# A change to a kernel

A Trainium2 kernel in Tile. Each change is traced through the code before it is run; then its result is given, and at the end why.

## The inputs

From the reference program:

~~~python
D_MODEL = 1024
BATCH = 1
SEQ = 256
DEPTH = 2
D_FF = 2816
NSA_HEADS = 8
NSA_GROUPS = 2
NSA_HPG = NSA_HEADS // NSA_GROUPS
NSA_DH = 64
CMP_BLOCK = 32
CMP_STRIDE = 16
CMP_HIDDEN = 256
SEL_BLOCK = 64
SEL_TOPN = 16
WINDOW = 512
Q_BLOCK = 64
GLA_HEADS = 4
GLA_DK = 128
GLA_DV = 256
GLA_RANK = 16
GLA_TAU = 16.0
GLA_CHUNK = 64
REL_BUCKETS = 32
REL_MAX_DIST = 1024
EPS = 1e-6
NEG = -1e30
W_IN_SPLITS = (
    NSA_HEADS * NSA_DH,
    6 * NSA_GROUPS * NSA_DH,
    3 * NSA_HEADS,
    GLA_HEADS * GLA_DK,
    GLA_HEADS * GLA_DK,
    GLA_HEADS * GLA_DV,
    GLA_RANK,
    GLA_HEADS * GLA_DV,
    2 * D_MODEL,
)
D_IN = sum(W_IN_SPLITS)
kernel_name = "hybrid_nsa_gla_macaron_t5bias"
_drawn_inputs = setup_inputs
def setup_inputs(seed: int = 0) -> dict:
    key = jax.random.key(seed)
    ks = jax.random.split(key, 32)
    f32 = jnp.float32
    L, D = DEPTH, D_MODEL
    def w(k, shape, fan_in):
        return jax.random.normal(k, shape, f32) * fan_in ** -0.5
    def gain(k, shape):
        return 1.0 + 0.05 * jax.random.normal(k, shape, f32)
    return {
        "x": jax.random.normal(ks[0], (BATCH, SEQ, D), f32),
        "rel_table": 0.2 * jax.random.normal(ks[1], (REL_BUCKETS, NSA_HEADS), f32),
        "ffn1_norm": gain(ks[2], (L, D)),
        "ffn1_w_gate": w(ks[3], (L, D, D_FF), D),
        "ffn1_w_up": w(ks[4], (L, D, D_FF), D),
        "ffn1_w_down": w(ks[5], (L, D_FF, D), D_FF),
        "mix_norm": gain(ks[6], (L, D)),
        "w_in": w(ks[7], (L, D, D_IN), D),
        "cmp_pos_k": 0.5 * jax.random.normal(ks[8], (L, CMP_BLOCK, NSA_DH), f32),
        "cmp_pos_v": 0.5 * jax.random.normal(ks[9], (L, CMP_BLOCK, NSA_DH), f32),
        "cmp_k_w1": w(ks[10], (L, CMP_BLOCK * NSA_DH, CMP_HIDDEN), CMP_BLOCK * NSA_DH),
        "cmp_k_w2": w(ks[11], (L, CMP_HIDDEN, NSA_DH), CMP_HIDDEN),
        "cmp_v_w1": w(ks[12], (L, CMP_BLOCK * NSA_DH, CMP_HIDDEN), CMP_BLOCK * NSA_DH),
        "cmp_v_w2": w(ks[13], (L, CMP_HIDDEN, NSA_DH), CMP_HIDDEN),
        "gla_a_w2": w(ks[14], (L, GLA_RANK, GLA_HEADS * GLA_DK), GLA_RANK),
        "gla_a_b": 0.1 * jax.random.normal(ks[15], (L, GLA_HEADS * GLA_DK), f32),
        "gla_out_norm": gain(ks[16], (L, GLA_HEADS * GLA_DV)),
        "w_branch_nsa": w(ks[17], (L, NSA_HEADS * NSA_DH, D), NSA_HEADS * NSA_DH),
        "w_branch_gla": w(ks[18], (L, GLA_HEADS * GLA_DV, D), GLA_HEADS * GLA_DV),
        "w_out": w(ks[19], (L, D, D), D),
        "ffn2_norm": gain(ks[20], (L, D)),
        "ffn2_w_gate": w(ks[21], (L, D, D_FF), D),
        "ffn2_w_up": w(ks[22], (L, D, D_FF), D),
        "ffn2_w_down": w(ks[23], (L, D_FF, D), D_FF),
        "final_norm": gain(ks[24], (D,)),
    }
def setup_inputs(seed=0):
    import zlib
    import numpy as np
    out = dict(_drawn_inputs(seed))
    spreads = {}
    factors = {'cmp_pos_k': 4.106, 'gla_a_b': 2.979}
    for name, (base, spread) in spreads.items():
        noise = np.random.default_rng([zlib.crc32(name.encode()), seed]).standard_normal(out[name].shape)
        drawn = base * np.exp(spread * noise) if base else spread * noise
        out[name] = __import__('jax').numpy.asarray(drawn.astype(out[name].dtype))
    for name, factor in factors.items():
        out[name] = (out[name] * factor).astype(out[name].dtype)
    return out
~~~

## The kernel

This version passes the check below. Parts that the changes do not touch are left out, as marked.

~~~python
import numpy as np
import concourse.bass as bass
import concourse.tile as tile
from concourse import mybir
F32 = mybir.dt.float32
F32R = mybir.dt.float32r
I32 = mybir.dt.int32
AF = mybir.ActivationFunctionType
OP = mybir.AluOpType
AX = mybir.AxisListType
PSUM = bass.MemoryType.PSUM
DRAM = bass.MemoryType.DRAM
P = 128
D = 1024
T = 256
L = 2
FF = 2816
NK = D // P
NFF = FF // P
H = 8
G = 2
DH = 64
NC = 15
HG = 4
DK = 128
DV = 256
EPS = 1e-6
NEG = -1e30
N_RAW = 3
N_SPLIT = 3
class Weights:
    def __init__(self, nc, pools, chunks):
        self.nc, self.pools, self.chunks = nc, pools, chunks
        self.raw, self.split = {}, {}
        self.n_load = self.n_take = 0
        self.at = (0, 0)
        self.n_prep = (-1, 1)
        self.cast_done = []
    def load(self, n):
        while self.n_load < min(n, len(self.chunks)):
            ap, rows, cols = self.chunks[self.n_load]
            t = self.pools["raw"].tile([P, 2048], F32, name=f"raw{self.n_load}", tag="raw")
            width = rows * cols
            if self.n_load < 3:
                half = width // 2
                for o, e in ((0, half // 2), (half // 2, half), (half, width)) if self.n_load == 1 else ((0, half), (half, width)):
                    self.nc.sync.dma_start(t[:, o:e], ap[:, o:e])
            else:
                self.nc.sync.dma_start(t[:, :width], ap)
            self.raw[self.n_load] = t
            self.n_load += 1
    def cast(self):
        c, part = self.at
        if c >= len(self.chunks):
            return
        self.load(c + 1)
        _, rows, cols = self.chunks[c]
        if part == 0:
            self.split[c] = tuple(
                self.pools["w"].tile([P, 2048], F32R, name=f"w{x}{c}", tag=f"w{x}") for x in "hl"
            )
        wh, wl = self.split[c]
        cut = (rows + 1) // 2 * cols
        s = slice(0, cut) if part == 0 else slice(cut, rows * cols)
        self.nc.scalar.activation(wh[:, s], self.raw[c][:, s], AF.Copy)
        self.cast_done.append((c, part, s))
        self.at = (c, 1) if part == 0 else (c + 1, 0)
    def prep(self):
        self.cast()
        if not self.cast_done:
            return
        c, part, s = self.cast_done.pop(0)
        wh, wl = self.split[c]
        self.nc.vector.tensor_sub(wl[:, s], self.raw[c][:, s], wh[:, s].bitcast(F32))
        self.n_prep = (c, part)
        if part == 1:
            del self.raw[c]
            self.load(c + 1 + N_RAW)
    def take(self):
        c = self.n_take
        self.n_take += 1
        while self.n_prep < (c, 1):
            self.prep()
        _, rows, cols = self.chunks[c]
        wh, wl = self.split.pop(c)
        return tuple(x[:, : rows * cols].rearrange("p (r c) -> p r c", c=cols) for x in (wh, wl))
class Trunk:
    def __init__(self, tc, a, out):
        self.tc, self.nc, self.a, self.out = tc, tc.nc, a, out
        self.pct = {}
    def bank(self, name, tag="sd"):
        return self.ps[tag].tile([P, 512], F32, name=name, tag=tag)
    def t4(self, name, dt=F32):
        return self.pt4.tile([P, 1024], dt, name=name, tag="t4")
    def t2(self, name, dt=F32):
        return self.pt2.tile([P, 512], dt, name=name, tag="t2")
    def small(self, shape, name, bufs=2):
        return self.psm.tile(shape, F32, name=f"{name}_{self.uid()}", tag=name, bufs=bufs)
    def mm3(self, out, lh, ll, rh, rl, first, last):
        mm = self.nc.tensor.matmul
        mm(out, lh, rh, start=first, stop=False, skip_group_check=True)
        mm(out, lh, rl, start=False, stop=False, skip_group_check=True)
        mm(out, ll, rh, start=False, stop=last, skip_group_check=True)
    def mm2(self, b, lh, ll, x, first, last):
        mm = self.nc.tensor.matmul
        mm(b, lh, x[2], start=first, stop=False, skip_group_check=True)
        mm(b[:, 0:T], ll, x[0], start=False, stop=last, skip_group_check=True)
    def mmt(self, b, x, tt, wh, wl, first, last):
        s = slice(tt * P, tt * P + P)
        self.mm3(b, x[0][:, s], x[1][:, s], wh, wl, first, last)
    def halves(self, o, b):
        self.nc.scalar.activation(o, b[:, T : 2 * T], AF.Copy)
        self.nc.vector.tensor_add(o, b[:, 0:T], o)
    def splits(self, name, n):
        out = []
        for i in range(0, n, 2):
            t = self.t4(f"{name}{i}_{self.uid()}", F32R)
            out += [(t[:, o : o + T], t[:, o + T : o + 2 * T], t[:, o : o + 2 * T]) for o in (0, 512)]
        return out
    def mm(self, out, l, r, first=True, last=True):
        self.nc.tensor.matmul(out, l, r, start=first, stop=last, skip_group_check=True)
    def post_x(self, j, gain):
        self.split_x(j, gain)
        self.square(j)
    def split_x(self, j, gain):
        nc = self.nc
        x = self.x[j]
        nc.scalar.activation(self.xh[j], x, AF.Copy, scale=gain)
        nc.vector.scalar_tensor_tensor(
            self.xl[j], x, gain, self.xh[j].bitcast(F32), op0=OP.mult, op1=OP.subtract
        )
    def square(self, j, own=False):
        sq = self.psq.tile([P, T], F32, name=f"sq{self.uid()}", tag="sq" if j else "acc")
        self.nc.scalar.activation(sq, self.x[j], AF.Square)
        if j == 0:
            self.acc = sq
        elif own:
            self.own = sq
        else:
            self.nc.vector.tensor_add(self.acc, self.acc, sq)
    def uid(self):
        self._uid = getattr(self, "_uid", 0) + 1
        return self._uid
    def stat(self):
        self.st = self.bank(f"st{self.uid()}")
        self.sums(self.acc, True, True)
    def sums(self, sq, first, last):
        for tt in range(2):
            self.mm(self.st[:, tt : tt + 1], sq[:, tt * P : tt * P + P], self.ones, first and tt == 0, last)
    def rstd_col(self):
        nc = self.nc
        ms = self.small([P, 2], "ms")
        nc.vector.tensor_scalar(ms, self.st[:, 0:2], 1.0 / D, EPS, op0=OP.mult, op1=OP.add)
        self.rs = self.small([P, 2], "rs")
        nc.gpsimd.tensor_tensor(self.rs, ms, self.mhalf[:, 0:2], op=OP.pow)
    def rstd_row(self):
        nc = self.nc
        b = self.bank(f"rb{self.uid()}")
        for tt in range(2):
            self.mm(b[:, tt * P : tt * P + P], self.rs[:, tt : tt + 1].to_broadcast([P, P]), self.ident)
        self.rbc = self.prb.tile([P, T], F32, name=f"rbc{self.uid()}", tag="rbc")
        nc.vector.tensor_copy(self.rbc, b[:, 0:T])
    def pair(self, ps, n0, n1, wh, wl, ks=range(NK)):
        for n in range(n0, n1):
            for k in ks:
                r = n * NK + k
                self.mm3(ps[:, n * T : n * T + T], wh[:, r], wl[:, r], self.xh[k], self.xl[k],
                         n == 0 and k == 0, k == NK - 1)
    def lead_pair(self, ps, wh, wl, stat=True):
        for k in range(NK - 1):
            for n in range(2):
                r = n * NK + k
                self.mm3(ps[:, n * T : n * T + T], wh[:, r], wl[:, r], self.xh[k], self.xl[k],
                         n == 0 and k == 0, False)
        k = NK - 1
        for n in range(2):
            r = n * NK + k
            self.mm3(ps[:, n * T : n * T + T], wh[:, r], wl[:, r], self.xh[k], self.xl[k], False, True)
        if stat:
            self.stat()
            self.rstd_col()
    def final_x(self, j):
        if j == 0:
            self.fin = [[self.bank(f"fin{t}{e}") for e in range(2)] for t in range(2)]
        xg = self.xg.pop(j)
        for tt in range(2):
            self.nc.tensor.transpose(self.fin[tt][j // 4][:, j % 4 * P : j % 4 * P + P], xg[:, tt * P : tt * P + P], self.ident)
    def ffn(self, l, f, next_gain, hook=None):
        nc, W = self.nc, self.W
        start = l == 0 and f == 0
        hs = []
        lows = []
        def gate(i, b):
            u = self.t2(f"u{self.uid()}")
            g = u[:, 0:T]
            self.halves(g, b)
            nc.vector.tensor_mul(g, g, self.rbc)
            nc.scalar.activation(g, g, AF.Silu)
            return u
        def gate2(u):
            nc.vector.tensor_mul(u[:, 0:T], u[:, 0:T], self.rbc)
        def up(i, u, b):
            if i % 2 == 0:
                hs.extend(self.splits("h", 2))
            h = u[:, T : 2 * T]
            self.halves(h, b)
            nc.vector.tensor_mul(h, u[:, 0:T], h)
            nc.scalar.activation(hs[i][0], h, AF.Copy)
            lows.append((hs[i][1], h, hs[i][0].bitcast(F32)))
        def low():
            nc.vector.tensor_sub(*lows.pop(0))
        wait = None
        for i in range(NFF):
            wh, wl = W.take()
            bs = [self.bank(f"ff{self.uid()}") for _ in range(2)]
            if i == 0:
                for k in range(NK):
                    for n in range(2):
                        r = n * NK + k
                        self.mm2(bs[n], wh[:, r], wl[:, r], self.xx[k], k == 0, k == NK - 1)
                if not start:
                    self.stat()
                    self.rstd_col()
                    W.prep()
                W.prep()
                wait = bs
                continue
            for k in range(NK):
                self.mm2(bs[0], wh[:, k], wl[:, k], self.xx[k], k == 0, k == NK - 1)
            if i == 1:
                if start:
                    self.stat()
                    self.rstd_col()
                    self.constants()
                else:
                    self.rstd_row()
                    u0 = gate(0, wait[0])
                    gate2(u0)
                    up(0, u0, wait[1])
            if not (i == 1 and start):
                u = gate(i, bs[0])
            W.prep()
            if not (i == 1 and start):
                gate2(u)
            for k in range(NK):
                self.mm2(bs[1], wh[:, NK + k], wl[:, NK + k], self.xx[k], k == 0, k == NK - 1)
            if i == 1 and start:
                self.rstd_row()
                u0 = gate(0, wait[0])
                W.prep()
                gate2(u0)
                up(0, u0, wait[1])
                u = gate(i, bs[0])
                W.prep()
                gate2(u)
                up(i, u, bs[1])
            else:
                up(i, u, bs[1])
                W.prep()
            low()
            if hook:
                hook(i)
        while lows:
            low()
        for j in range(NK):
            b = self.bank(f"dn{self.uid()}", "mm")
            for half in range(2):
                wh, wl = W.take()
                for r in range(11):
                    k = half * 11 + r
                    self.mmx(j, b, wh[:, r], wl[:, r], hs[k], k == 0, k == NFF - 1)
                if half == 0 or j < NK - 1:
                    W.prep()
                    W.prep()
                if next_gain is None and half == 0 and j > 0:
                    self.final_x(j - 1)
                    if j == NK - 1:
                        self.st = self.bank("stl")
                        self.sums(self.acc, True, False)
            self.add_half(j, b)
            if next_gain is None:
                self.square(j, own=j == NK - 1)
                xg = self.t2(f"xg{j}")[:, 0:T]
                nc.vector.tensor_scalar(xg, self.x[j], self.final[:, j : j + 1], None, op0=OP.mult)
                self.xg[j] = xg
            else:
                self.post_x(j, next_gain[:, j : j + 1])
        W.prep()
        W.prep()
    def mmx(self, j, b, lh, ll, x, first, last):
        if j < NK - 1:
            self.mm2(b, lh, ll, x, first, last)
        else:
            self.mm3(b[:, 0:T], lh, ll, x[0], x[1], first, last)
    def add_half(self, j, b):
        for s in (slice(0, T), slice(T, 2 * T))[: 2 if j < NK - 1 else 1]:
            self.nc.vector.scalar_tensor_tensor(self.x[j], b[:, s], 0.5, self.x[j], op0=OP.mult, op1=OP.add)
    def mixer(self, l, next_gain):
        nc, W = self.nc, self.W
        gens = []
        def slot():
            for g in list(gens):
                try:
                    next(g)
                except StopIteration:
                    gens.remove(g)
        def T_pair(evac):
            wh, wl = W.take()
            ps = self.bank(f"mm{self.uid()}", "mm")
            for n in range(2):
                self.pair(ps, n, n + 1, wh, wl, range(0, 4))
                slot()
                self.pair(ps, n, n + 1, wh, wl, range(4, 8))
                if n == 1:
                    evac(ps)
                W.prep()
                slot()
        def scaled(out, ps, c=None):
            i0 = ps.rearrange("p (n t) -> p n t", n=2)
            r = self.rbc.unsqueeze(1).broadcast_to([P, 2, T])
            if c is None:
                nc.vector.tensor_tensor(out, i0, r, op=OP.mult)
            else:
                nc.vector.scalar_tensor_tensor(out, i0, c, r, op0=OP.mult, op1=OP.mult)
        wh, wl = W.take()
        ps = self.bank(f"mm{self.uid()}", "mm")
        self.lead_pair(ps, wh, wl)
        for x in range(3, 8):
            self.load_w1(l, x // 4, x % 4)
        W.prep()
        W.prep()
        kvs = self.t4(f"kvs{l}")
        kk = kvs[:, 0:512].rearrange("p (b t) -> p b t", b=2)
# ... lines 334 to 338 left out
        gcmp = self.small([P, 2, 8], "gcmp", 1)
        vb_ps = [self.bank(f"vg{self.uid()}") for _ in range(2)]
        for half in range(2):
            wh, wl = W.take()
            for tt in range(2):
                for r in range(4):
                    k = half * 4 + r
                    s = slice(tt * P, tt * P + P)
                    self.mm3(vb_ps[tt][:, 0:296], self.xh[k][:, s], self.xl[k][:, s], wh[:, r], wl[:, r],
                             k == 0, k == NK - 1)
            if half == 0:
                self.rstd_row()
                kc = self.t2(f"kc{l}")
                scaled(kc.rearrange("p (n t) -> p n t", n=2), ps)
                def cmp():
                    yield from self.compress(l, kc)
                    while not q_done:
                        yield
                    self.pct[l] = yield from self.cmp_probs(l, q, gcmp)
                q_done = []
                gens.append(cmp())
                rs2 = self.small([P, 2], "rs2")
                nc.vector.tensor_scalar(rs2, self.rs, 0.5, None, op0=OP.mult)
            W.prep()
            W.prep()
            slot()
        for tt in range(2):
            rc = self.rs[:, tt : tt + 1]
            b = vb_ps[tt]
            nc.vector.tensor_scalar(vs[:, tt], b[:, 0:256], rc, None, op0=OP.mult)
            nc.vector.tensor_scalar(alr[:, tt], b[:, 280:296], rc, None, op0=OP.mult)
            nc.scalar.activation(gth[:, tt], b[:, 256:280], AF.Tanh, scale=rs2[:, tt : tt + 1])
        for tt in range(2):
            g4 = gth[:, tt].rearrange("p (g i b) -> p b i g", g=2, i=4)
            for b in range(2):
                nc.vector.tensor_scalar(gat[:, b, :, :, 1 - tt], g4[:, b + 1], 1.0, None, op0=OP.add)
            nc.vector.tensor_scalar(
                gcmp[:, 1 - tt], gth[:, tt].rearrange("p (h b) -> p b h", b=3)[:, 0], 1.0, None, op0=OP.add
            )
        gla = {}
        qs = [self.t4(f"qs{g}{l}", F32R).rearrange("p (i t) -> p i t", i=4) for g in range(2)]
        kh = self.t4(f"kh{l}", F32R).rearrange("p (g b t) -> p g b t", g=2, b=2)
        kl = self.t4(f"kl{l}", F32R).rearrange("p (g b t) -> p g b t", g=2, b=2)
        hi = [slice(0, 64), slice(64, 128)]
        def k_evac(ps):
            scaled(kk, ps)
            nc.gpsimd.memset(kl.rearrange("p g b t -> p (g b t)").bitcast(F32), 0.0)
            for g in range(2):
                for r in (hi[g], hi[1 - g]):
                    nc.scalar.activation(kh[r, g], kk[hi[g]], AF.Copy)
            def later():
                yield
                for g in range(2):
                    nc.vector.tensor_sub(kl[hi[g], g], kk[hi[g]], kh[hi[g], g].bitcast(F32))
            gens.append(later())
        def q_evac(i):
            def go(ps):
                o = q[:, i : i + 2]
                scaled(o, ps, DH ** -0.5)
                for g in range(2):
                    nc.scalar.activation(qs[g][hi[g], i : i + 2], o[hi[g]], AF.Copy)
                def later():
                    yield
                    for g in range(2):
                        nc.vector.tensor_sub(qs[g][hi[1 - g], i : i + 2], o[hi[g]], qs[g][hi[g], i : i + 2].bitcast(F32))
                gens.append(later())
            return go
        T_pair(k_evac)
        T_pair(q_evac(0))
        T_pair(q_evac(2))
        q_done.append(True)
        self.oa = self.splits("oa", 4)
        vb = [self.t4(f"vb{tt}{l}") for tt in range(2)]
        rt = [self.t4(f"rt{tt}{l}") for tt in range(2)]
        self.ob = []
        qr = self.t4(f"qr{l}")
        kr = self.t4(f"kr{l}")
        def side():
            yield
            yield
            yield
            yield from self.attend(l, q, qs, kh, kl, vs, gat, gcmp)
            yield from self.gla_gates(l, alr, gla)
            yield from self.gla_mid(l, qr, kr, gla)
            yield from self.gla_out(l, qr, vb, rt, rs2, gla)
        gens.append(side())
        for t in (qr, kr):
            t3 = t.rearrange("p (h t) -> p h t", h=4)
            c = DK ** -0.5 if t is qr else None
            for i in range(2):
                T_pair(lambda ps: scaled(t3[:, 2 * i : 2 * i + 2], ps, c))
        def block(evac):
            bs = [self.bank(f"mm{self.uid()}", "mm") for _ in range(2)]
            for half in range(2):
                wh, wl = W.take()
                for tt in range(2):
                    rest = None
                    for r in range(4):
                        k = half * 4 + r
                        self.mmt(bs[tt], self.xx[k], tt, wh[:, r], wl[:, r], k == 0, k == NK - 1)
                        if r == 1:
                            slot()
                    if half == 1:
                        rest = evac(tt, bs[tt])
                    W.prep()
                    if rest:
                        rest()
                    slot()
        def v_evac(n):
            def go(tt, b):
                nc.scalar.activation(vb[tt][:, n * 512 : n * 512 + 512], b, AF.Copy, scale=self.rs[:, tt : tt + 1])
            return go
        def r_evac(n):
            def go(tt, b):
                th = self.t2(f"rth{self.uid()}")
                nc.scalar.activation(th, b, AF.Tanh, scale=rs2[:, tt : tt + 1])
                o = rt[tt][:, n * 512 : n * 512 + 512]
                return lambda: nc.vector.scalar_tensor_tensor(o, th, 1.0, b, op0=OP.add, op1=OP.mult)
            return go
        for n in range(2):
            block(v_evac(n))
        for n in range(2):
            block(r_evac(n))
        gm = []
        for n in range(2):
            gm.append([self.t4(f"gm{n}{tt}{l}") for tt in range(2)])
            for e in range(2):
                block(lambda tt, b: nc.scalar.activation(
                    gm[n][tt][:, e * 512 : e * 512 + 512], b, AF.Tanh, scale=rs2[:, tt : tt + 1]) and None)
        while gens:
            slot()
        y = []
        def gated(n, e, tt, b, o, c=slice(0, 512)):
            g = gm[n][tt][:, e * 512 + c.start : e * 512 + c.stop]
            nc.vector.scalar_tensor_tensor(o[:, c], g, 1.0, b[:, c], op0=OP.add, op1=OP.mult)
        def turn(u, tt, yb, qs=(0, 1)):
            for q in qs:
                for i in range(2):
                    c = (2 * q + i) * P
                    nc.tensor.transpose(yb[q][:, i * T + tt * P : i * T + tt * P + P], u[:, c : c + P], self.ident)
        def parts(t, bank, tokens):
            t4 = t.rearrange("p (n x t) -> p n x t", n=2, x=2)
            o, lo = t4[:, :, 0, tokens], t4[:, :, 1, tokens]
            b = bank.rearrange("p (n t) -> p n t", n=2)[:, :, tokens]
            nc.scalar.activation(o, b, AF.Copy)
            nc.vector.tensor_sub(lo, b, o.bitcast(F32))
        all_t, halves = slice(0, T), (slice(0, P), slice(P, T))
        pending = []
        for e in range(2):
            b0 = [self.bank(f"mg{self.uid()}", "mm") for _ in range(2)]
            b1 = [self.bank(f"mg{self.uid()}") for _ in range(2)]
            u = [self.t2(f"ym{self.uid()}") for _ in range(2)]
            v = [self.t2(f"yn{self.uid()}") for _ in range(2)]
            ys = [self.t4(f"y{e}{q}{l}", F32R) for q in range(2)]
            for t in ys:
                y += [(t[:, o : o + T], t[:, o + T : o + 2 * T], t[:, o : o + 2 * T]) for o in (0, 512)]
            for c in range(3):
                wh, wl = W.take()
                for tt in range(2):
                    b = b1[tt] if c else b0[tt]
                    for r in range(4):
                        x = self.oa[r] if c == 0 else self.ob[4 * c - 4 + r]
                        self.mmt(b, x, tt, wh[:, r], wl[:, r], c < 2 and r == 0, c != 1 and r == 3)
                    if c == 0:
                        gated(0, e, tt, b, u[tt])
                    while pending:
                        pending.pop(0)()
                    if c == 2 and tt == 0:
                        yb = [self.bank(f"yt{self.uid()}") for _ in range(2)]
                        gated(1, e, 0, b, v[0])
                        nc.vector.tensor_add(u[0], u[0], v[0])
                        def first(u=u, yb=yb, ys=ys, e=e):
                            turn(u[0], 0, yb)
                            if e == 1:
                                for q in range(2):
                                    parts(ys[q], yb[q], halves[0])
                        pending.append(first)
                    elif c == 2 and e == 0:
                        gated(1, e, 1, b, v[1])
                        nc.vector.tensor_add(u[1], u[1], v[1])
                        def second(u=u, yb=yb, ys=ys):
                            turn(u[1], 1, yb)
                            for q in range(2):
                                parts(ys[q], yb[q], all_t)
                        pending.append(second)
                    elif c == 2:
                        for q in range(2):
                            s = slice(q * T, q * T + T)
                            gated(1, e, 1, b, v[1], s)
                            nc.vector.tensor_add(u[1][:, s], u[1][:, s], v[1][:, s])
                    W.prep()
        wh, wl = W.take()
        bs = [self.bank(f"wo{self.uid()}", "mm") for _ in range(2)]
        for q in range(2):
            for n in range(2):
                for k in range(4 * q, 4 * q + 4):
                    self.mm2(bs[n], wh[:, n * NK + k], wl[:, n * NK + k], y[k], k == 0, k == NK - 1)
                if q == 0:
                    turn(u[1], 1, yb, (n,))
                    parts(ys[n], yb[n], halves[1])
                else:
                    self.add_half(n, bs[n])
                    W.prep()
                    self.post_x(n, next_gain[:, n : n + 1])
        for i in range(1, 4):
            wh, wl = W.take()
            for n in range(2):
                j = 2 * i + n
                b = self.bank(f"wo{self.uid()}", "mm")
                for k in range(NK):
                    self.mmx(j, b, wh[:, n * NK + k], wl[:, n * NK + k], y[k], k == 0, k == NK - 1)
                self.add_half(j, b)
                if j < NK - 1:
                    W.prep()
                self.post_x(j, next_gain[:, j : j + 1])
        W.prep()
    def load_w1(self, l, kv, i):
        t = self.t4(f"w1_{l}{kv}{i}")
        self.nc.gpsimd.dma_start(t, self.a["w1"][l, kv, :, i * 1024 : i * 1024 + 1024])
        self.w1[l, kv, i] = t.rearrange("p (j n) -> p j n", n=256)
    def compress(self, l, kc):
        nc = self.nc
        kt = self.t4(f"kt{l}").rearrange("p (v g t) -> p v g t", v=2, g=2)
        bl = self.t4(f"bl{l}").rearrange("p (v j m) -> p v j m", v=2, m=32)
        for v in range(2):
            for g in range(2):
                rows = slice(64 * g, 64 * g + 64)
                nc.scalar.activation(kt[0:64, v, g, :], kc[rows, v * T : v * T + T], AF.Copy)
                nc.scalar.activation(kt[64:128, v, g, 0 : T - 1], kc[rows, v * T + 1 : v * T + T], AF.Copy)
            yield
        for v in range(2):
            nc.vector.memset(bl[:, v, :, 30:32], 0.0)
            for g in range(2):
                k3 = kt[:, v, g, :].rearrange("p (a r) -> p r a", r=16)
                for half in range(2):
                    nc.vector.tensor_tensor(
                        bl[:, v, 8 * half : 8 * half + 8, g * NC : g * NC + NC],
                        k3[:, 0:16:2, half : half + NC],
                        self.pos[:, l, v, 8 * half : 8 * half + 8].unsqueeze(2).broadcast_to([P, 8, NC]),
                        op=OP.add,
                    )
            yield
# ... lines 581 to 591 left out
        h4 = self.t2(f"h4{l}")
        nc.scalar.activation(h4, hb, AF.Copy)
        yield
        yield
        yield
        ht = self.bank(f"ht{l}")
        for v in range(2):
            for e in range(2):
                n = v * 2 + e
                self.mm(ht[:, n * 32 : n * 32 + 32], h4[:, v * 256 + e * P : v * 256 + e * P + P], self.sel)
        th = self.small([P, 128], "cth", 1)
        sl = self.small([P, 4, 32], "csl", 1)
        nc.scalar.activation(th, ht[:, 0:128], AF.Tanh, scale=0.5)
        yield
        nc.vector.scalar_tensor_tensor(sl.rearrange("p n m -> p (n m)"), th, 1.0, ht[:, 0:128], op0=OP.add, op1=OP.mult)
        yield
        yield
# ... lines 609 to 614 left out
        for g in range(2):
            for e in range(2):
                self.mm(vbk[0:NC, 64 * g : 64 * g + 64], sl[:, 2 + e, g * NC : g * NC + NC], self.w2[:, l, 1, e, :],
                        e == 0 and g == 0, e == 1)
        self.kcm = self.small([P, 2 * NC], "kcm", 1)
        vcm = self.small([16, P], "vcm", 1)
        nc.vector.memset(self.kcm, 0.0)
        for g in range(2):
            rows = slice(64 * g, 64 * g + 64)
            nc.scalar.activation(self.kcm[rows, g * NC : g * NC + NC], kb[rows, 0:NC], AF.Copy, scale=0.5)
        nc.scalar.activation(vcm[0:NC, :], vbk[0:NC, 0:P], AF.Copy, scale=0.5)
        yield
        yield
        rp = self.bank(f"rp{l}")
        self.mm(rp[0:120, 0:P], self.rep[0:NC, :], vcm[0:NC, :])
        self.vblk = self.psm.tile([P, 512], F32, name=f"vblk{l}", tag="vblk", bufs=1)
        nc.vector.tensor_tensor(
            self.vblk[0:120, :].rearrange("p (i g d) -> p i g d", i=4, g=2),
            rp[0:120, 0:P].rearrange("p (g d) -> p g d", g=2).unsqueeze(1).broadcast_to([120, 4, 2, 64]),
            self.bdm[0:120, :].rearrange("p (i g) -> p i g", i=4).unsqueeze(3).broadcast_to([120, 4, 2, 64]),
            op=OP.mult,
        )
    def gla_gates(self, l, alr, out):
        nc = self.nc
        tp = self.bank(f"at{l}")
        for tt in range(2):
            nc.tensor.transpose(tp[0:16, tt * P : tt * P + P], alr[:, tt, :], self.ident)
        at = self.at3
        for r in (0, 64):
            nc.scalar.activation(at[r : r + 16], tp[0:16, 0:T], AF.Copy)
        nc.vector.tensor_sub(at[32:48], tp[0:16, 0:T], at[0:16].bitcast(F32))
        yield
        yield
        yield
        A, B = self.t4(f"ga{l}"), self.t4(f"gb{l}")
        for i in range(2):
# ... lines 651 to 658 left out
            yield
        halves = [slice(x, x + 512) for x in (0, 512)]
        for f, kw in ((AF.Abs, {}), (AF.Exp, dict(scale=-1.0)), (AF.Ln, dict(bias=self.ones[:, 0:1]))):
            for s in halves:
                nc.scalar.activation(B[:, s], A[:, s] if f == AF.Abs else B[:, s], f, **kw)
            yield
        yield
        C, E = self.t4(f"gc{l}"), self.t4(f"ge{l}")
        for x, s in enumerate(halves):
            nc.vector.scalar_tensor_tensor(A[:, s], A[:, s], 0.0, B[:, s], op0=OP.min, op1=OP.subtract)
            for h in (2 * x, 2 * x + 1):
                sh = slice(h * T, h * T + T)
                nc.vector.tensor_tensor_scan(B[:, sh], self.smask, A[:, sh], initial=0.0, op0=OP.mult, op1=OP.add)
            yield
            nc.scalar.activation(C[:, s], B[:, s], AF.Exp, scale=1.0 / 16)
            nc.scalar.activation(A[:, s], B[:, s], AF.Exp, scale=-1.0 / 16)
            b3 = B[:, s].rearrange("p (c t) -> p c t", t=64)
            nc.vector.tensor_tensor(E[:, s].rearrange("p (c t) -> p c t", t=64), b3[:, :, 63:64].broadcast_to([P, 8, 64]), b3,
# ... lines 677 to 690 left out
        for tt in range(2):
# ... lines 692 to 700 left out
        for tt in range(2):
# ... lines 702 to 709 left out
    def gla_out(self, l, qd, vb, rt, rs2, g):
# ... lines 711 to 713 left out
        def state(h):
            S = self.t4(f"S{h}{l}")
# ... lines 716 to 726 left out
        def outs(h):
            S = states.pop(h)
# ... lines 729 to 768 left out
        def low(lows):
            for o, b, gain, oh in lows:
                nc.vector.scalar_tensor_tensor(o, b, gain, oh, op0=OP.mult, op1=OP.subtract)
        def head(h):
            state(h)
            yield
            yield
            on = yield from outs(h)
            yield
            yield
            lo = back(h, on)
            yield
            low(lo)
# ... lines 782 to 792 left out
    def attend(self, l, q, qs, kh, kl, vs, gat, gcmp):
        nc = self.nc
        nxt = {}
        def scores(i, b):
            def biased(L, mx, g, x, src):
                h = 4 * g + i
                s, bias = ((slice(0, 256), self.bias[:, h, :]), (slice(256, 384), self.bias[:, h, P:T]))[x]
                nc.vector.tensor_tensor_reduce(L[:, s], src, bias, scale=1.0, scalar=-3e38, op0=OP.add, op1=OP.max,
                                               accum_out=mx[:, 2 * g + x : 2 * g + x + 1])
            S = []
# ... lines 803 to 826 left out
        def exps(Ls, nm):
            sm = self.small([P, 4], "sm", 3)
            for g in range(2):
                for x, s in enumerate((slice(0, 256), slice(256, 384))):
                    n = slice(2 * g + x, 2 * g + x + 1)
                    nc.scalar.activation(Ls[g][:, s], Ls[g][:, s], AF.Exp, bias=nm[:, n], accum_out=sm[:, n])
            return sm
        def scale(i, b, Ls, sm):
            rc = self.small([P, 4], "rc", 3)
            nc.vector.reciprocal(rc, sm)
            nc.vector.scalar_tensor_tensor(rc, rc, 0.5, gat[:, b, i].rearrange("p g t -> p (g t)"), op0=OP.mult, op1=OP.mult)
            for g in range(2):
                nc.vector.tensor_scalar(Ls[g][:, 0:256], Ls[g][:, 0:256], rc[:, 2 * g : 2 * g + 1], None, op0=OP.mult)
                nc.vector.tensor_scalar(Ls[g][:, 256:384], Ls[g][:, 256:384], rc[:, 2 * g + 1 : 2 * g + 2], None, op0=OP.mult)
        def turn(Ls):
            pts = []
            for g in range(2):
                tb = self.bank(f"pt{self.uid()}")
                nc.tensor.transpose(tb[:, 0:P], Ls[g][:, 256:384], self.ident)
                nc.tensor.transpose(tb[:, P:T], Ls[g][:, 0:P], self.ident)
                nc.tensor.transpose(tb[:, T : T + P], Ls[g][:, P:T], self.ident)
                pt = self.t2(f"PT{self.uid()}")
                nc.scalar.activation(pt[:, 0:384], tb[:, 0:384], AF.Copy)
                pts.append(pt)
            return pts
        def values(i, b, pts, O):
            for g in range(2):
                o = O[64 * g : 64 * g + 64]
                v = slice(b * P + 64 * g, b * P + 64 * g + 64)
                self.mm(o[:, 0:T], vs[:, 0, v], pts[g][:, 0:T], b == 0, False)
                self.mm(o[:, P:T], vs[:, 1, v], pts[g][:, T : T + P], False, False)
        units = [(i, b) for i in range(4) for b in range(2)]
        live = {}
        O = None
        last = None
        for n in range(len(units) + 2):
            if n >= 2:
                i, b = units[n - 2]
                if b == 0:
                    O = self.bank(f"O{i}{l}")
# ... lines 867 to 899 left out
        for x, tt in enumerate((1, 0)):
# ... lines 901 to 928 left out
        for x, tt in ((1, 0), (0, 1)):
# ... lines 930 to 934 left out
    def go(self):
        from contextlib import ExitStack
        nc, tc, a = self.nc, self.tc, self.a
        with ExitStack() as st:
            pool = lambda n, b, **k: st.enter_context(tc.tile_pool(name=n, bufs=b, **k))
# ... lines 940 to 951 left out
                def ffn_chunks(f):
                    for i in range(NFF):
                        chunks.append((a["gu"][l, f, i], 16, P))
                    for i in range(16):
                        chunks.append((a["wd"][l, f, i], 11, P))
# ... lines 957 to 964 left out
            self.xs = cp.tile([P, NK, T], F32, name="xs")
            self.x = [self.xs[:, j, :] for j in range(NK)]
            xs = [cp.tile([P, 2 * T], F32R, name=f"xs{j}") for j in range(NK)]
# ... lines 968 to 971 left out
            sm = cp.tile([P, 80], F32, name="sm")
            first = pools["raw"].tile([P, 2048], F32, name="raw0", tag="raw")
# ... lines 974 to 992 left out
            cst = cp.tile([P, 544], F32, name="cst")
# ... lines 994 to 1001 left out
            self.ones = cp.tile([P, 1], F32, name="ones")
            self.mhalf = cp.tile([P, 8], F32, name="mhalf")
            nc.vector.memset(self.ones, 1.0)
            nc.vector.memset(self.mhalf, -0.5)
            w0 = W.split[0] = tuple(pools["w"].tile([P, 2048], F32R, name=f"w{x}0", tag=f"w{x}") for x in "hl")
# ... lines 1007 to 1011 left out
            w1 = W.split[1] = tuple(pools["w"].tile([P, 2048], F32R, name=f"w{x}1", tag=f"w{x}") for x in "hl")
# ... lines 1013 to 1020 left out
            def constants():
                nc.gpsimd.dma_start(cst[:, 128:544], a["cst"][:, 128:544])
                self.cmask = cp.tile([P, P], I32, name="cmask")
                nc.gpsimd.dma_start(self.cmask, a["cmask"])
                self.pos = cp.tile([P, L, 2, 16], F32, name="pos")
                nc.gpsimd.dma_start(self.pos, a["pos"])
                self.w2 = cp.tile([P, L, 2, 2, 64], F32, name="w2")
                nc.gpsimd.dma_start(self.w2, a["w2"])
                self.aw3 = cp.tile([80, L, 512], F32R, name="aw3")
                self.at3 = cp.tile([80, T], F32R, name="at3")
# ... lines 1031 to 1036 left out
                rel = self.rel = cp.tile([33, 8], F32, name="rel")
# ... lines 1038 to 1040 left out
                self.bias = cp.tile([P, H, T], F32, name="bias")
                self.att = [cp.tile([P, 512], F32, name=f"att{i}") for i in range(2)]
# ... lines 1043 to 1048 left out
            self.acc = self.psq.tile([P, T], F32, name="acc0", tag="acc")
            nc.vector.tensor_add(self.acc, sq[0][:, 0:256], sq[0][:, 256:512])
            W.prep()
            def bias_hook(i):
                if i == 5:
# ... lines 1054 to 1057 left out
                    self.f1 = dr.tile([8, 383], F32, name="f1")
                    nc.gpsimd.dma_start(self.f1, fs[0:8, 0:383])
                if 7 <= i < 19 and i % 3 == 1:
                    x = i // 3 - 2
                    f1 = self.f1[2 * x : 2 * x + 2, :]
                    fd = dr.tile([2, P, 383], F32, name=f"fd{x}")
# ... lines 1064 to 1072 left out
                def hook(i, l=l):
                    if l == 0:
                        bias_hook(i)
                    if i == NFF - 1:
                        for x in range(3):
                            self.load_w1(l, 0, x)
# ... lines 1079 to 1093 left out
def _bucket(n):
    exact = 16
    nf = np.maximum(n, 1).astype(np.float32)
    r = np.log(nf / np.float32(exact)) / np.float32(np.log(1024 / exact)) * np.float32(32 - exact)
    return np.where(n < exact, n, np.minimum(exact + r.astype(np.int32), 31))
# ... lines 1099 to 1118 left out
    tiles = lambda w: w.reshape(w.shape[0] // P, P, -1)
# ... lines 1120 to 1141 left out
    wt, vg, wr, wb, wo = [], [], [], [], []
# ... lines 1143 to 1159 left out
def kernel(**inputs):
    import concourse.bacc as _bacc
    from concourse.bass_utils import run_bass_kernel_spmd as _run
    arrays = _layout(inputs)
    nc = _bacc.Bacc("TRN2", target_bir_lowering=False, num_devices=1)
    aps = {k: nc.dram_tensor(f"in_{k}", x.shape, mybir.dt.from_np(x.dtype), kind="ExternalInput").ap() for k, x in arrays.items()}
    out = nc.dram_tensor("out", (2, P, D), F32, kind="ExternalOutput").ap()
    with tile.TileContext(nc) as tc:
        Trunk(tc, aps, out).go()
    r = _run(nc, [{f"in_{k}": x for k, x in arrays.items()}], core_ids=[0])
    o = r.results[0]["out"]
    return o.reshape(1, T, D)
~~~

## The check

Each version is built for the chip and then run in the instruction-level simulator with its race detector on. The run must end, and the outputs must be finite and agree with the reference within bounds. A version can fail by a data race, a semaphore race, a deadlock, NaN or inf, wrong values, a read of memory that it has not written, or a refusal by the build. The simulator fills memory that was never written with NaN and refuses most reads of bytes that still belong to an earlier tile. Tile gives a tile its slot at its first write; tiles of one tag take their slots in the order in which the code first writes them, while other ready work may be reordered; a deadlock over slots is found when the kernel is built.

## Change 1, to the kernel above

~~~diff
--- before.py
+++ after.py
@@ -105,9 +105,19 @@
         mm = self.nc.tensor.matmul
         mm(b, lh, x[2], start=first, stop=False, skip_group_check=True)
         mm(b[:, 0:T], ll, x[0], start=False, stop=last, skip_group_check=True)
-    def mmt(self, b, x, tt, wh, wl, first, last):
+    def mm22(self, b, lh, ll, xs, first):
+        mm = self.nc.tensor.matmul
+        for k in range(2):
+            mm(b, lh[:, k], xs[k][2], start=first and k == 0, stop=False, skip_group_check=True)
+        for k in range(2):
+            mm(b[:, 0:T], ll[:, k], xs[k][0], start=False, stop=False, skip_group_check=True)
+    def mmt(self, b, xs, tt, wh, wl, first, last, order="A0 B0 C0 A1 B1 C1"):
         s = slice(tt * P, tt * P + P)
-        self.mm3(b, x[0][:, s], x[1][:, s], wh, wl, first, last)
+        ops = order.split()
+        for n, (o, k) in enumerate(ops):
+            k = int(k)
+            self.nc.tensor.matmul(b, xs[k][1 if o == "C" else 0][:, s], wl[:, k] if o == "B" else wh[:, k],
+                                  start=first and n == 0, stop=last and n == len(ops) - 1, skip_group_check=True)
     def halves(self, o, b):
         self.nc.scalar.activation(o, b[:, T : 2 * T], AF.Copy)
         self.nc.vector.tensor_add(o, b[:, 0:T], o)
@@ -266,9 +276,12 @@
             b = self.bank(f"dn{self.uid()}", "mm")
             for half in range(2):
                 wh, wl = W.take()
-                for r in range(11):
+                last = j == NK - 1 and half == 1
+                if not last:
+                    self.mm22(b, wh[:, 0:2], wl[:, 0:2], hs[11 * half : 11 * half + 2], half == 0)
+                for r in range(0 if last else 2, 11):
                     k = half * 11 + r
-                    self.mmx(j, b, wh[:, r], wl[:, r], hs[k], k == 0, k == NFF - 1)
+                    self.mmx(last, b, wh[:, r], wl[:, r], hs[k], False, k == NFF - 1)
                 if half == 0 or j < NK - 1:
                     W.prep()
                     W.prep()
@@ -277,7 +290,9 @@
                     if j == NK - 1:
                         self.st = self.bank("stl")
                         self.sums(self.acc, True, False)
-            self.add_half(j, b)
+                if j == NK - 1 and half == 0:
+                    self.add_half(j, b, (1,))
+            self.add_half(j, b, (0,) if j == NK - 1 else (1, 0))
             if next_gain is None:
                 self.square(j, own=j == NK - 1)
                 xg = self.t2(f"xg{j}")[:, 0:T]
@@ -287,13 +302,14 @@
                 self.post_x(j, next_gain[:, j : j + 1])
         W.prep()
         W.prep()
-    def mmx(self, j, b, lh, ll, x, first, last):
-        if j < NK - 1:
+    def mmx(self, tail, b, lh, ll, x, first, last):
+        if not tail:
             self.mm2(b, lh, ll, x, first, last)
         else:
             self.mm3(b[:, 0:T], lh, ll, x[0], x[1], first, last)
-    def add_half(self, j, b):
-        for s in (slice(0, T), slice(T, 2 * T))[: 2 if j < NK - 1 else 1]:
+    def add_half(self, j, b, parts=(1, 0)):
+        for p in parts:
+            s = slice(p * T, p * T + T)
             self.nc.vector.scalar_tensor_tensor(self.x[j], b[:, s], 0.5, self.x[j], op0=OP.mult, op1=OP.add)
     def mixer(self, l, next_gain):
         nc, W = self.nc, self.W
@@ -427,16 +443,16 @@
             c = DK ** -0.5 if t is qr else None
             for i in range(2):
                 T_pair(lambda ps: scaled(t3[:, 2 * i : 2 * i + 2], ps, c))
-        def block(evac):
+        def block(evac, order="A0 B0 C0 A1 B1 C1"):
             bs = [self.bank(f"mm{self.uid()}", "mm") for _ in range(2)]
             for half in range(2):
                 wh, wl = W.take()
                 for tt in range(2):
                     rest = None
-                    for r in range(4):
+                    for r in (0, 2):
                         k = half * 4 + r
-                        self.mmt(bs[tt], self.xx[k], tt, wh[:, r], wl[:, r], k == 0, k == NK - 1)
-                        if r == 1:
+                        self.mmt(bs[tt], self.xx[k : k + 2], tt, wh[:, r : r + 2], wl[:, r : r + 2], k == 0, k == NK - 2, order)
+                        if r == 0:
                             slot()
                     if half == 1:
                         rest = evac(tt, bs[tt])
@@ -451,9 +467,10 @@
         def r_evac(n):
             def go(tt, b):
                 th = self.t2(f"rth{self.uid()}")
+                o = rt[tt][:, n * 512 : n * 512 + 512]
                 nc.scalar.activation(th, b, AF.Tanh, scale=rs2[:, tt : tt + 1])
-                o = rt[tt][:, n * 512 : n * 512 + 512]
-                return lambda: nc.vector.scalar_tensor_tensor(o, th, 1.0, b, op0=OP.add, op1=OP.mult)
+                nc.scalar.activation(o, b, AF.Copy)
+                return lambda: nc.vector.scalar_tensor_tensor(o, th, 1.0, o, op0=OP.add, op1=OP.mult)
             return go
         for n in range(2):
             block(v_evac(n))
@@ -464,7 +481,8 @@
             gm.append([self.t4(f"gm{n}{tt}{l}") for tt in range(2)])
             for e in range(2):
                 block(lambda tt, b: nc.scalar.activation(
-                    gm[n][tt][:, e * 512 : e * 512 + 512], b, AF.Tanh, scale=rs2[:, tt : tt + 1]) and None)
+                    gm[n][tt][:, e * 512 : e * 512 + 512], b, AF.Tanh, scale=rs2[:, tt : tt + 1]) and None,
+                    (("A0 C0 B0 A1 C1 B1", "A0 A1 B0 B1 C0 C1"), ("C0 A0 B0 C1 A1 B1", "A0 B0 A1 B1 C0 C1"))[l][n])
         while gens:
             slot()
         y = []
@@ -496,9 +514,9 @@
                 wh, wl = W.take()
                 for tt in range(2):
                     b = b1[tt] if c else b0[tt]
-                    for r in range(4):
-                        x = self.oa[r] if c == 0 else self.ob[4 * c - 4 + r]
-                        self.mmt(b, x, tt, wh[:, r], wl[:, r], c < 2 and r == 0, c != 1 and r == 3)
+                    xs = self.oa if c == 0 else self.ob[4 * c - 4 : 4 * c]
+                    for r in (0, 2):
+                        self.mmt(b, xs[r : r + 2], tt, wh[:, r : r + 2], wl[:, r : r + 2], c < 2 and r == 0, c != 1 and r == 2)
                     if c == 0:
                         gated(0, e, tt, b, u[tt])
                     while pending:
@@ -527,27 +545,37 @@
                             gated(1, e, 1, b, v[1], s)
                             nc.vector.tensor_add(u[1][:, s], u[1][:, s], v[1][:, s])
                     W.prep()
-        wh, wl = W.take()
-        bs = [self.bank(f"wo{self.uid()}", "mm") for _ in range(2)]
-        for q in range(2):
-            for n in range(2):
-                for k in range(4 * q, 4 * q + 4):
-                    self.mm2(bs[n], wh[:, n * NK + k], wl[:, n * NK + k], y[k], k == 0, k == NK - 1)
-                if q == 0:
-                    turn(u[1], 1, yb, (n,))
-                    parts(ys[n], yb[n], halves[1])
-                else:
-                    self.add_half(n, bs[n])
-                    W.prep()
-                    self.post_x(n, next_gain[:, n : n + 1])
-        for i in range(1, 4):
+                    if e == 1 and c == 0 and tt == 1:
+                        W.prep()
+        ws = [W.take() for _ in range(2)]
+        bs = [self.bank(f"wo{self.uid()}", "sd" if j < 2 else "mm") for j in range(4)]
+        def out(j, ks):
+            wh, wl = ws[j // 2]
+            for k in ks:
+                r = j % 2 * NK + k
+                self.mm2(bs[j], wh[:, r], wl[:, r], y[k], k == 0, k == NK - 1)
+        for j in range(4):
+            out(j, range(4))
+            if j == 2:
+                turn(u[1], 1, yb)
+                for q in range(2):
+                    parts(ys[q], yb[q], halves[1])
+        for j in range(4):
+            out(j, range(4, NK))
+            self.add_half(j, bs[j])
+            if j:
+                W.prep()
+            self.post_x(j, next_gain[:, j : j + 1])
+        for i in range(2, 4):
             wh, wl = W.take()
             for n in range(2):
                 j = 2 * i + n
                 b = self.bank(f"wo{self.uid()}", "mm")
                 for k in range(NK):
-                    self.mmx(j, b, wh[:, n * NK + k], wl[:, n * NK + k], y[k], k == 0, k == NK - 1)
-                self.add_half(j, b)
+                    self.mmx(j == NK - 1 and k > 3, b, wh[:, n * NK + k], wl[:, n * NK + k], y[k], k == 0, k == NK - 1)
+                    if j == NK - 1 and k == 3:
+                        self.add_half(j, b, (1,))
+                self.add_half(j, b, (0,) if j == NK - 1 else (1, 0))
                 if j < NK - 1:
                     W.prep()
                 self.post_x(j, next_gain[:, j : j + 1])
~~~

### Trace

**Step 1. Hunks in diff order.**
- `mm22` is new: two k-chunks go into one 512-column bank, hi weights first and then lo weights. `mmt` now takes a list of two tuples and an order string.
- `ffn` down loop: `mm22` replaces r=0,1, `mmx` takes a `tail` flag, and `add_half` is split for j=7 (tag "mm").
- `mmx`/`add_half`: new signatures; column parts go in the order (1, 0).
- `block`: pairs r=0,2 with an `order` argument.
- `r_evac`: ScalarE copies the bank into `o`; the DVE op then reads `o`, not PSUM.
- `gm` blocks: four order strings indexed `[l][n]`.
- e loop: paired `mmt` over `self.oa`/`self.ob`, plus one extra `W.prep()` at e=1, c=0, tt=1.
- wo: two takes at once, banks 0,1 from "sd" and 2,3 from "mm", and `turn`/`parts` after j==2. The i loop runs 2..3, with j=7 split at k=3.

**Step 2. Does the down sum keep every term and exactly one start?** For j=0, half=0, `mm22` starts on k=0 with `x[2]`, 512 wide, so the bits of the whole bank are cleared and all columns are written. k=1 adds, then ll×hi goes to columns 0:256 for both. r=2..10 follow through `mm2`. Half 1: `hs[11:13]` with first=False, then k=13..21, stop at 21. `wh[:, 0:2]` is [P,2,128], so `lh[:, k]` is [P,128], a legal stationary operand. For j=7, half 1, `last` is True, so range(0, 11) goes through `mm3` into `b[:, 0:T]` with no start. All 22 chunks appear once with three products each.

**Step 3. Is the early read of bank j=7 ordered and complete?** `add_half(j, b, (1,))` runs after half 0 and reads columns 256:512, holding hi×lo for k=0..10. Half 1 writes only columns 0:256, so column part 1 is final. Both accesses share a physical bank, and simultaneous access would be a collision. Tile orders any two engines on one bank within a tensor, so the DVE read sits between the PE groups. The Trainium skill's PSUM page says hardware allows a synchronised read of a partial sum, and a DVE read does not change the written bits, so half 1 accumulates correctly. The final `(0,)` adds the other part: each part reaches `self.x[7]` once.

**Step 4. wo at j=7.** k=0..3 use `tail=False`, with k=0 starting over all 512 columns. After k==3, part 1 is added. k=4..7 use `mm3` into 0:256, and part 0 follows. For j=4..6 the tail flag is False and (1, 0) covers both parts. The argument closes as in step 3.

**Step 5. `mmt` terms.** A is hi×wh, B is hi×wl, C is lo×wh, matching the old `mm3`. The default and the four other strings each name A0 A1 B0 B1 C0 C1 once. In `block`, k takes 0, 2, 4, 6: start at k==0 and n==0, stop at k==NK-2=6 and n==5. A leading "C0" is also a full 512-column write, so start on it is sound. In the e loop, c=0 starts and stops b0; c=1 starts b1 without stop; c=2 continues and stops at r=2. `self.ob[4 * c - 4 : 4 * c]` gives 0:4 and 4:8. `self.oa`, from `splits`, is a list, and `self.ob` begins as `[]`. The definition of `self.xx` is left out; only indexing of it is visible.

**Step 6. `r_evac`.** `o` is now first written by ScalarE, before `W.prep()` instead of after it. `W.prep` creates no t4 tile and `slot()` comes after `rest()`, so t4's first-write order is unchanged. The copy is fp32 to fp32. The DVE op reads `th` and `o`, both SBUF, and writes `o` over exactly its own elements. Tile orders the ScalarE write before the DVE read. Values equal (th+1)·b as before.

**Step 7. Could the extra prep or double take lock the split slots?** N_SPLIT is 3, so casting chunk n needs the matmuls of n-3. Let X be the chunk at e=1, c=0. The hand-made start is partly left out, so both plausible phases are followed.
- Last cast (X+1,1) at take(X): tt0 casts (X+2,0), tt1 (X+2,1), extra (X+3,0). The extra needs X, whose matmuls are already emitted. X+1 casts (X+3,1), (X+4,0); X+2 casts (X+4,1), (X+5,0). Each new chunk waits on matmuls already issued. The takes of X+3 and X+4 follow.
- Last cast one half further: X+1 at tt0 casts (X+4,0), needing X+1's own tt1 matmuls, emitted later. Those need `ob`, weights already split, and bank b1[1]; none waits on a ScalarE op behind that cast, so it stalls and then proceeds. The same holds for (X+5,0) in X+2, where `pending` runs only after the matmuls.

In the wo loop, j=0 has no prep. j=1 casts at most (X+6,0), needing X+3, whose last use `out(1, ...)` is already emitted. j=3 casts at most (X+7,0), needing X+4, finished by `out(3, ...)`. The preps total 1+3+2+1+1=8, equal to the old 8, so the later phase is unchanged. Raw buffers are freed in `prep` as before.

**Step 8. PSUM slots in wo.** The final ffn keeps four `fin` banks and `stl` together, so "sd" has at least five. First writes on sd for e=1: b1[0], b1[1], yb[0], yb[1], then wo0, wo1. If wo1 must reuse a slot, b1[0] was last read by `gated(1, e, 0, ...)`, emitted earlier. On mm, wo2 and wo3 follow b0, read at c=0. Banks for j=4,5 wait on `add_half(2)` and `add_half(3)`, both earlier. No cycle forms.

**Step 9. Are y[0..7] written before use?** `out(j, range(4))` reads the e=0 tiles; their `second` closure ran at e=1, c=0, tt=0. y[4..7] are the e=1 tiles: tokens 0:128 come from `first`, popped at c=2, tt=1. Tokens 128:256 come from `turn(u[1], 1, yb)` and `parts(..., halves[1])` after j==2, before any `out(j, range(4, NK))`. `u[1]` is complete by then, from the two column pieces q=0,1. Weight row `r = j % 2 * NK + k` with `ws[j // 2]` matches the old `n * NK + k`. The start at k==0 is on each bank separately, and each keeps its bits between its two groups because no other matmul touches it.

**Step 10. Weighing.** No fault was found in terms, flags, order or slots. The riskiest new access is the mid-group read of columns 256:512 while columns 0:256 of that bank still accumulate; `self.mm3(b[:, 0:T], ...)` with first=False, plus Tile's bank ordering, closes it. The residual risk is slot phase hidden in the omitted prologue. The forecast is a pass.

Verdict before the run: it passes the check (chance of passing: 88 in 100).

### Result

The version passed the check. It also gave the right result on a Trainium2 chip.

## Why change 1 passed

A near version deadlocked:

~~~text
DeadlockException: Deadlock detected!
Tile wh76_4293 (needed by I-4295, InstActivation from kernel.py::65) is waiting for a slot of tag 'wh' of pool 'w' (bufs=3); all of that tag's slots are held by wh73_4135, wh74_4190, wh75_4237.
Tile raw79_4379 (needed by I-4380, InstDMACopy from kernel.py::49) is waiting for a slot of tag 'raw' of pool 'raw' (bufs=3); all of that tag's slots are held by raw76_4194, raw77_4241, raw78_4297.
If the tiles on a line above must be live at the same time, raise bufs= for their tag or give some of them another tag.
  line 1196, in kernel: with tile.TileContext(nc) as tc:
~~~

From that version to this one:

~~~diff
--- before.py
+++ after.py
@@ -561,5 +561,4 @@
                 for q in range(2):
                     parts(ys[q], yb[q], halves[1])
-                W.prep()
         for j in range(4):
             out(j, range(4, NK))
~~~

The tight place is the end of `mixer`. The new split at j=7 makes the matmuls for k=4..7 wait, through the shared bank, for `self.add_half(j, b, (1,))`. That DVE operation follows the DVE half of `post_x(6)`, which needs `xh[6]` from ScalarE.

By recount the chunks of `w_out` in layer 0 are 70 to 73. With eight preps as step 7 counts them (the extra one in e=1, and seven from j=1 to the end; the four ordinary ones at c=1 and c=2 are besides), the j=6 prep casts the second half of 75. The first half of 76 is cast only by the final `W.prep()`, after the last matmul on 73 and both j=7 adds. The count is kept by `if j: W.prep()` and the absence of a prep in `if j == 2:`.

The near version has nine. Its j=6 prep casts into `wh76` while `wh73`, `wh74` and `wh75` fill `bufs=3`, as the message prints. `wh73` is released only after the j=7 matmuls. The likely cycle is cast of 76, ScalarE part of `post_x(6)`, its DVE part, the mid-group add, j=7 matmuls, `wh73`. The message names the tags, not this chain. `raw79` is a consequence: `raw76` is held for the stuck cast. The rule comes from the code and the message.

The trace in hindsight. The forecast was right. Step 7 decided it: its prep count of 8 recounts correctly, and the near version shows that nine deadlocks. Its second phase, "one half further", is the real one, by recount from the near message: the cast before chunk 67 ends at the first half of 69. The phase itself was a guess over left-out lines. The step stopped at j=3 and relied on the equal total; it never set the j=6 cast against the mid-group add that the same change places at j=7, the new wait that, in the likely cycle above, makes an early cast fatal. Step 4 checked that add only for values and, through step 3, for bank ordering. The pass settles the doubts on slot phase and on the mid-group read; the chip run also gave the right result.

To carry over. When a change adds a mid-group PSUM read or moves a prefetch in a rotating weight pool, number the chunk each prefetch claims to the end of the loop, and check that the chunk it evicts has no later matmul waiting on an engine queued behind that prefetch.
